# A change to a kernel

A Trainium2 kernel in Tile. Each change is traced through the code before it is run; then its result is given, and at the end why.

## The inputs

From the reference program:

~~~python
D_MODEL = 1024
BATCH = 1
SEQ = 512
DEPTH = 1
CHUNK = 64
Q_BLOCK = 128
MEM_LEN = 256
MIX_WIDTH = D_MODEL
FOX_WIDTH = MIX_WIDTH // 2
FOX_HEAD_DIM = 64
FOX_HEADS = FOX_WIDTH // FOX_HEAD_DIM
GLA_WIDTH = MIX_WIDTH - FOX_WIDTH
GLA_HEADS = 4
GLA_VALUE_DIM = GLA_WIDTH // GLA_HEADS
GLA_KEY_DIM = GLA_VALUE_DIM // 2
GLA_KEY_WIDTH = GLA_HEADS * GLA_KEY_DIM
GLA_GATE_RANK = 16
GLA_TAU = 16.0
XATTN_HEADS = 4
XATTN_HEAD_DIM = D_MODEL // XATTN_HEADS
D_FF = 4 * D_MODEL
EPS = 1e-6
IN_SIZES = (FOX_WIDTH, FOX_WIDTH, FOX_WIDTH, FOX_HEADS,
            GLA_KEY_WIDTH, GLA_KEY_WIDTH, GLA_WIDTH, GLA_GATE_RANK, GLA_WIDTH)
IN_WIDTH = sum(IN_SIZES)
HEAD_DIM = 64
DA_HEADS = 8
DA_V_DIM = 2 * HEAD_DIM
NSA_HEADS = 16
NSA_GROUPS = 2
NSA_HPG = NSA_HEADS // NSA_GROUPS
CMP_BLOCK = 32
CMP_STRIDE = 16
CMP_HIDDEN = 256
SLC_BLOCK = 64
SLC_TOPN = 16
WIN = 512
SLC_Q_BLOCK = 64
D_FF_2 = 2816
ROPE_THETA = 10000.0
NEG_INF = -1e30
FORCE_SCORE = 1e9
NSA_GATE_W = 3 * NSA_HEADS
def setup_inputs(seed=0):
    out = dict(first_inputs(seed))
    for name, value in second_inputs(seed + 1).items():
        if name != "x":
            out[name + "_2"] = value
    return out
def setup_inputs(seed=0):
    import zlib
    import numpy as np
    out = dict(_drawn_inputs(seed))
    spreads = {}
    factors = {'norm_mix_g': 2.891,
     'fox_b_f': 3.05,
     'fox_q_norm_g': 8.0,
     'fox_k_norm_g': 8.0,
     'gla_b_gate': 8.0,
     'gla_out_norm_g': 6.88,
     'norm_xattn_g': 8.0,
     'norm_mem_g': 8.0,
     'xattn_q_norm_g': 8.0,
     'xattn_k_norm_g': 8.0,
     'norm_mlp_g': 3.374,
     'ffn1_norm_2': 4.391,
     'mix_norm_2': 3.837,
     'da_head_norm_2': 35.056,
     'cmp_pos_2': 24.956,
     'ffn2_norm_2': 13.514}
    for name, (base, spread) in spreads.items():
        noise = np.random.default_rng([zlib.crc32(name.encode()), seed]).standard_normal(out[name].shape)
        drawn = base * np.exp(spread * noise) if base else spread * noise
        out[name] = __import__('jax').numpy.asarray(drawn.astype(out[name].dtype))
    for name, factor in factors.items():
        out[name] = (out[name] * factor).astype(out[name].dtype)
    return out
~~~

## The kernel

This version passes the check below. Parts that the changes do not touch are left out, as marked.

~~~python
from contextlib import ExitStack
import numpy as np
import concourse.bass as bass
import concourse.bacc as bacc
import concourse.tile as tile
from concourse import mybir
from concourse.bass_utils import run_bass_kernel_spmd
F32 = mybir.dt.float32
F32R = mybir.dt.float32r
BF16 = mybir.dt.bfloat16
I32 = mybir.dt.int32
AF = mybir.ActivationFunctionType
OP = mybir.AluOpType
AX = mybir.AxisListType
S = 512
D = 1024
ML = 256
EPS = 1e-6
FF2 = 2816
NEG = -1e30
GCOLS = {}
_c = 0
# ... lines 23 to 27 left out
NGC = _c
SMALLPAD = 16
# ... lines 30 to 33 left out
    wait = [None, None]
# ... lines 35 to 38 left out
        wait[i] = None
# ... lines 40 to 48 left out
LATER = "later"
def both(*gens):
    live = [[g, 1] for i, g in enumerate(gens) if g is not None]
    while live:
        for x in list(live):
            for _ in range(x[1]):
                try:
                    v = next(x[0])
                except StopIteration:
                    live.remove(x)
                    break
                if v is not LATER:
                    yield v
# ... lines 62 to 64 left out
    more = True
# ... lines 66 to 83 left out
def flush(g):
    for v in g:
        assert not callable(v) or v()
class Lines:
    def __init__(self, pool):
        self.pool = pool
    def tile(self, shape, dtype, name, **kw):
        step = 64 if dtype == BF16 else 32
        n = int(np.prod(shape[1:]))
        if n % step == 0:
            return self.pool.tile(shape, dtype, name=name, **kw)
        assert len(shape) == 2
        return self.pool.tile([shape[0], -(-n // step) * step], dtype, name=name, **kw)[:, :n]
class Net:
# ... lines 98 to 113 left out
    def ps(self, name="lin"):
        return self.psum[name].tile([128, 512], F32, name=name)
    def mm(self, out, lhsT, rhs, start, stop, **kw):
        self.nc.tensor.matmul(out, lhsT, rhs, start=start, stop=stop, **kw)
    def tt(self, out, in0, in1, op):
        self.nc.vector.tensor_tensor(out, in0, in1, op=op)
    def stt(self, out, in0, scalar, in1, op0, op1):
        self.nc.vector.scalar_tensor_tensor(out, in0, scalar, in1, op0=op0, op1=op1)
    def act(self, out, in_, func, **kw):
        self.nc.scalar.activation(out, in_, func, **kw)
    def lo(self, out, full, hi):
        self.tt(out, full, hi.bitcast(F32), OP.subtract)
    def T(self, tag, p=128, n=512):
        return self.tmp.tile([128, 512], F32, name="t" + tag, bufs=self.tb.get(tag, 2))[:p, :n]
    def R(self, n=512):
        return self.tmp.tile([128, 512], F32R, name="r", bufs=3)[:, :n]
    def split(self, src, pool, tag, n=512, hring=False, lring=False):
        hi = self.R(n) if hring else pool.tile([128, n], F32R, name=tag + "h")
        lo = self.R(n) if lring else pool.tile([128, n], F32R, name=tag + "l")
        self.act(hi, src, AF.Copy)
        self.lo(lo, src, hi)
        return hi, lo
    def gcol(self, name, i=0):
        return self.gc[:, GCOLS[name][0] + i:GCOLS[name][0] + i + 1]
    def wsub(self, ap, keep=None):
        _, kt, n = ap.shape
        raw = self.wraw.tile([128, 1024], F32, name="wraw")
# ... lines 141 to 143 left out
        for c in range(0, kt * n, step):
            m = min(step, kt * n - c)
            if keep:
                self.kept += 1
                t = keep.tile([128, 2, m], F32R, name=f"wk{self.kept}")
            else:
                t = self.wspl.tile([128, 2, 512], F32R, name="wspl")
# ... lines 151 to 157 left out
        ps = self.ps(bank)
# ... lines 159 to 173 left out
    def nat(self, w, X, ntok, evac, W=None):
        W = W or self.wsub(w[0]) + self.wsub(w[1])
# ... lines 176 to 187 left out
    def rsqrt(self, ps, m, d, eps=None):
        if m <= 8:
            v, r, t, o = (self.small.tile([128, 8], F32, name="rq" + x, bufs=2)[:, :m] for x in "vrto")
# ... lines 191 to 202 left out
    def token_rsqrt(self, sqs, n, d, sel):
        c = sel.shape[1]
        m = n // 128
        ps = self.ps("tr")
        for z, sq in enumerate(sqs):
            for i in range(m):
                self.mm(ps[:, i * c:(i + 1) * c], sq[:, i * 128:(i + 1) * 128], sel, z + i == 0,
                        z == len(sqs) - 1 and i == m - 1, skip_group_check=True)
        return self.rsqrt(ps[:, :m * c], m * c, d)
    def spread(self, r, n):
        ps = self.ps("tr")
        m = n // 128
        parts = self.small.tile([128, 2, 4], F32R, name="spr", bufs=2)
        self.act(parts[:, 0, :m], r, AF.Copy)
        self.lo(parts[:, 1, :m], r, parts[:, 0, :m])
        for i in range(m):
            for z in range(2):
                self.mm(ps[:, i * 128:(i + 1) * 128], parts[:, z, i:i + 1].to_broadcast([128, 128]), self.identr,
                        z == 0, z == 1)
        return ps[:, :n]
    def parts(self, h, g, k, n, pool):
        hi = pool.tile([128, n], F32R, name=f"x{k}h")
        lo = pool.tile([128, n], F32R, name=f"x{k}l")
        self.act(hi, h[k], AF.Copy, scale=self.gcol(g, k))
        self.stt(lo, h[k], self.gcol(g, k), hi.bitcast(F32), OP.mult, OP.subtract)
        return hi, lo
    def norm(self, h, g, n=S, pool=None, spool=None, X=None):
# ... lines 230 to 232 left out
        X = X or []
# ... lines 234 to 242 left out
        rb = spool.tile([128, n], F32, name="rstdb")
        self.act(rb, self.spread(rs, n), AF.Copy)
        rn = self.small.tile([128, n // 128], F32, name="rstdn", bufs=1) if spool is self.stat \
            else spool.tile([128, n // 128], F32, name="rstdn")
        self.nc.vector.tensor_copy(rn, rs)
        return X, rb, rn
    def out_proj(self, w, Y, scale=None, banks=("lin",)):
        for j in range(8):
            ps = yield from self.lin(w[j], Y, bank=banks[j % len(banks)])
            if scale is None:
                self.tt(self.h[j], ps, self.h[j], OP.add)
            else:
                self.stt(self.h[j], ps, scale, self.h[j], OP.mult, OP.add)
    def exps(self, ps, dst, rs):
        nm = self.small.tile([128, 1], F32, name="nm")
        self.nc.vector.tensor_reduce(nm, ps, axis=AX.X, op=OP.max, negate=True)
        self.act(dst, ps, AF.Exp, bias=nm, accum_out=rs)
    def softmax(self, ps, dst, factor=None):
        rs = self.small.tile([128, 1], F32, name="rs")
        self.exps(ps, dst, rs)
        ri = self.small.tile([128, 1], F32, name="ri")
        self.nc.vector.reciprocal(ri, rs)
        self.nc.gpsimd.tensor_scalar(dst, dst, ri, 1.0 if factor is None else factor, op0=OP.mult, op1=OP.mult)
    def causal(self, ps, qb):
        n = (qb + 1) * 128
        self.mm(ps[:, qb * 128:n], self.identb, self.maskb, False, True)
    @staticmethod
    def po(qb):
        return 128 * (qb * (qb + 1) // 2)
    def pt(self, P, kbs):
        ps = self.ps("tr")
        at, n = {}, 0
        for kb in kbs:
            at[kb] = n
            for qb in range(kb, 4):
                self.nc.tensor.transpose(ps[:, n:n + 128], P(qb, kb) if callable(P) else
                                         P[:, self.po(qb) + kb * 128:self.po(qb) + (kb + 1) * 128], self.ident)
                n += 128
        hi = self.ptp.tile([128, n], F32R, name=f"pth{kbs[0]}")
        lo = self.ptp.tile([128, n], F32R, name=f"ptl{kbs[0]}")
        self.act(hi, ps[:, :n], AF.Copy)
        self.lo(lo, ps[:, :n], hi)
        return at, (hi, lo), n // 128
# ... lines 286 to 302 left out
    def move(self, dst, src, q="lo"):
        self.q[q].dma_start(dst.bitcast(F32), src.bitcast(F32))
    def stacks(self, hi, lo, pool):
        U = pool.tile([128, 2, 512], F32R, name="qu")
        self.move(U[0:64, 0], hi[0:64], "hi")
        self.move(U[64:128, 0], lo[0:64])
        self.move(U[0:64, 1], lo[64:128])
        self.move(U[64:128, 1], hi[64:128], "hi")
        return U
    def dup(self, t, U, q="lo"):
        for j in range(2):
            for r in range(2):
                self.move(U[r * 64:(r + 1) * 64, j], t[j * 64:(j + 1) * 64], q)
        return U
    def fold(self, ps, dst):
        t = self.T("b", 64, 512)
        self.act(t, ps[64:128], AF.Copy)
        self.tt(dst, ps[0:64], t, OP.add)
    def head_tiles(self, w, X, rn, pool, gate, done, W=None):
        raw = pool.tile([128, 4, 256], F32, name="hraw", bufs=2)
        ss = self.small.tile([128, 16], F32, name="hss", bufs=2)
        def evac(i, ps):
            self.act(raw[:, i], ps, AF.Copy)
            sq = self.T("b")[:, :256]
            self.act(sq, ps, AF.Square)
            self.nc.vector.tensor_reduce(ss[:, 4 * i:4 * i + 4], sq.rearrange("p (h d) -> p h d", h=4),
                                         axis=AX.X, op=OP.add)
        yield from self.nat(w, X, 4, evac, W)
        yield LATER
# ... lines 332 to 340 left out
        for t in range(2):
            while not gate(t):
                yield lambda: gate(t)
            ps = self.ps("tr")
            for i in range(4):
                self.nc.tensor.transpose(ps[:, i * 128:(i + 1) * 128], raw[:, i, t * 128:(t + 1) * 128], self.ident)
            yield 4 * 109
            done(t, ps)
    def scaled_split(self, ps, gain, hi, lo):
        self.act(hi, ps, AF.Copy, scale=gain)
        self.stt(lo, ps, gain, hi.bitcast(F32), OP.mult, OP.subtract)
    def rope(self, src, dst):
        sw = self.T("b")
        for q in range(4):
            self.q["rope"].dma_start(sw[q * 32:(q + 1) * 32], src[(q ^ 1) * 32:(q ^ 1) * 32 + 32])
        self.tt(dst, src, self.cost, OP.mult)
        yield LATER
        self.nc.gpsimd.tensor_tensor(sw, sw, self.sint, op=OP.mult)
        self.tt(dst, dst, sw, OP.add)
    def nat_parts(self, ps, scale, hi, lo):
        self.act(hi, ps, AF.Copy, scale=scale)
        self.stt(lo, ps, scale, hi.bitcast(F32), OP.mult, OP.subtract)
    def run(self):
        tc, nc, a = self.tc, self.nc, self.a
        with ExitStack() as ctx:
            def pool(name, bufs, c=ctx, side=None):
                kw = {"side": side} if side else {}
                return Lines(c.enter_context(tc.tile_pool(name=name, bufs=bufs, **kw)))
            def psum(c, **kw):
                self.psum = {k: c.enter_context(tc.tile_pool(name="ps" + k, bufs=b, space=bass.MemoryType.PSUM))
                             for k, b in kw.items()}
            attn = dict(lin=3, s=2, tr=2, o=1)
            dense = dict(lin=6, tr=2)
            self.newpool = pool
            self.newpsum = psum
# ... lines 376 to 379 left out
            self.small = ctx.enter_context(tc.tile_pool(name="small", bufs=8))
            self.small.tile([128, SMALLPAD], F32, name="fill", bufs=1)
            self.stat = pool("stat", 1)
            self.spill = ctx.enter_context(tc.tile_pool(name="spill", bufs=1, space=bass.MemoryType.DRAM))
            hctx = ExitStack()
            ctx.enter_context(tc.tile_pool(name="top", bufs=1, side="right")).tile([128, 24], F32, name="top")
# ... lines 386 to 412 left out
    def stage(self, name):
        for k in range(8):
            self.dbg(f"h_{name}", self.h[k], k)
    def setup(self):
        nc, a = self.nc, self.a
        self.ones = self.const.tile([128, 128], F32, name="ones")
        nc.vector.memset(self.ones, 1.0)
        self.gc = self.const.tile([128, NGC + 11], F32, name="gc")
# ... lines 421 to 425 left out
        for k in range(8):
            if k == 1:
                self.miscw = self.wsub(a["t_misc"][0])
            t = self.hp.tile([128, S], F32, name=f"h{k}")
            nc.sync.dma_start(t, a["xT"][k])
            self.h.append(t)
        self.ident = self.const.tile([128, 128], F32, name="ident")
        nc.gpsimd.dma_start(self.ident, a["ident"])
        self.identr = self.const.tile([128, 128], F32R, name="identr")
        nc.gpsimd.tensor_copy(self.identr, self.ident)
        self.mhalf = self.const.tile([128, 32], F32, name="mhalf")
        nc.vector.memset(self.mhalf, -0.5)
    def warm(self, n):
        for _ in range(n):
            self.mm(self.ps("tr")[:, :128], self.ones, self.ones, True, True)
    def late_setup(self):
        nc, a = self.nc, self.a
        self.identb = self.const.tile([128, 128], BF16, name="identb")
        nc.gpsimd.tensor_copy(self.identb, self.ident)
        self.maskb = self.const.tile([128, 128], BF16, name="maskb")
        m = self.T("b")[:, :128]
# ... lines 447 to 453 left out
    def mixer(self):
# ... lines 455 to 457 left out
        X = [self.parts(self.h, "mix", k, S, self.xp) for k in range(8)]
# ... lines 459 to 468 left out
        Y = [None] * 8
# ... lines 470 to 476 left out
            def fill():
                yield from self.fox_in(X, rb, rn, p1, p2, y, gates, first, self.gla_proj(0, X, rb, rn, p0))
# ... lines 479 to 483 left out
            def fill():
                yield from self.gla_proj(1, X, rb, rn, p1)
                yield from self.gla_gate(X, rb, p1)
# ... lines 487 to 490 left out
        with ExitStack() as c:
            rp = self.newpool("memraw", 1, c)
            mem = []
            for k in range(8):
                t = rp.tile([128, ML], F32, name=f"mem{k}")
# ... lines 496 to 501 left out
    def rowsel(self, pool, **kw):
        sel = pool.tile([128, 8], F32R, name="sel", **kw)
        raw = self.wraw.tile([128, 1024], F32, name="wraw")[:, :8]
        self.nc.sync.dma_start(raw, self.a["foxsel"])
        self.act(sel, raw, AF.Copy)
        return sel
    def log_sigmoids(self, srcs):
# ... lines 509 to 514 left out
        for e, (src, bias, rows) in zip(es, srcs):
            m = self.T("b")[rows]
            self.act(e, e, AF.Ln, bias=1.0)
            self.nc.vector.tensor_scalar(m, src, bias, 0.0, op0=OP.add, op1=OP.min)
            self.tt(m, m, e, OP.subtract)
            yield m
    def fox_in(self, X, rb, rn, p1, p2, y, gate, first, other):
        nc, a = self.nc, self.a
        r8 = slice(0, 8)
        def gates():
            mt = p1.tile([64, 512], F32, name="misc")
            self.tt(mt, gate[:64], rb[:64], OP.mult)
            yield LATER
            g2 = self.tmp.tile([64, 256], F32, name="g2", bufs=1)
            nc.sync.dma_start(g2[32:64], a["gate2"])
            srcs = [(mt[0:8], self.gcol("bf")[0:8], r8)]
            for i in range(2):
                ps = self.ps("s")
                self.mm(ps, g2[32:64, i * 128:(i + 1) * 128], mt[32:64], True, True)
                srcs.append((ps, self.gcol("bgate", i), slice(0, 128)))
            ls = self.log_sigmoids(srcs)
            c = self.T("a")
            on = self.T("a", 8)
            nc.vector.memset(on, 1.0)
            nc.vector.tensor_tensor_scan(c[r8], on, next(ls), 0.0, op0=OP.mult, op1=OP.add)
            cm = p1.tile([128, 512], F32R, name="cm")
            nc.vector.memset(cm.bitcast(F32), 0.0)
            self.act(cm[0:8], c[r8], AF.Copy)
            self.lo(cm[32:40], c[r8], cm[0:8])
            self.foxc = (cm, self.rowsel(self.small, bufs=1))
# ... lines 545 to 547 left out
            for i in range(2):
                cs = y.tile([128, 512], F32, name=f"cs{i}")
                nc.vector.tensor_tensor_scan(cs, rs, next(ls), 0.0, op0=OP.mult, op1=OP.add)
                self.cs.append(cs)
            yield 2 * 858
        V = p1.tile([128, 4, 8, 2, 64], F32R, name="foxv")
        self.foxv = V
        K = {}
        def key(g):
            def done(t, ps):
                kh, kl = self.R(), self.R()
                self.scaled_split(ps, self.gcol("foxk"), kh, kl)
                K[2 * g + t] = [self.dup(z, p2.tile([128, 2, 512], F32R, name=n), q)
                                for z, n, q in ((kh, "kd", "hi"), (kl, "kl", "lo"))]
            yield from self.head_tiles(a["n_fqk"][2 + g], X, rn, p1, lambda t: self.foxs >= 2 * (2 * g + t) - 2, done,
                                       None if g else first)
        def query(g):
            def done(t, ps):
                qh, ql = self.R(), self.R()
                self.scaled_split(ps, self.gx[:, 0:1], qh, ql)
                self.foxp[2 * g + t] = (*K[2 * g + t], self.stacks(qh, ql, p2))
            yield from self.head_tiles(a["n_fqk"][g], X, rn, p1, lambda t: self.foxs >= 2 * (2 * g + t) - 2, done)
        def value(g):
            def evac(i, ps):
                p = ps.rearrange("p (h d) -> p h d", h=4)
                self.nat_parts(p, rn[:, i:i + 1], V[:, i, 4 * g:4 * g + 4, 0, :], V[:, i, 4 * g:4 * g + 4, 1, :])
            yield from self.nat(a["n_fv"][g], X, 4, evac)
            self.foxvok[g] = True
        yield from pipe([key(0), gates(), query(0), value(0), other, key(1), query(1), value(1)])
    def fox_scores(self, h, P):
# ... lines 578 to 581 left out
        KD, KL, U = self.foxp[t]
        cm, sel = self.foxc
        for qb in range(4):
            n = (qb + 1) * 128
            q = slice(qb * 128, n)
            ps = self.ps("s")
            self.mm(ps[:, :n], U[:, j, q], KD[:, j, :n], True, False)
# ... lines 589 to 593 left out
    def fox(self, Y, y, p2):
        yt = {}
        def tail(h, P):
            t, j = divmod(h, 2)
            while not self.foxvok[t // 2]:
                yield lambda: self.foxvok[t // 2]
            o = self.ps("o")
            yield from self.av(o, P, lambda kb: [(self.foxv[:, kb, h], 0), (self.foxv[:, kb, h], 1)], True, True)
            if j == 0:
                yt[t] = p2.tile([128, 512], F32, name="yt", bufs=1)
            self.fold(o, yt[t][64 * j:64 * j + 64])
            if j:
                self.dbg("fox", yt[t], t)
                Y[t] = self.split(yt[t], y, f"y{t}")
        prev = None
        for h in range(8):
            P = p2.tile([128, 1280], F32, name="P")
# ... lines 611 to 613 left out
    def gla_proj(self, i, X, rb, rn, p1):
# ... lines 615 to 617 left out
        ps = yield from self.lin(a["t_gqk"][i], X)
        q = p1.tile([128, 512], F32, name=f"gq{i}")
# ... lines 620 to 624 left out
        ps = yield from self.lin(a["t_gqk"][2 + i], X)
# ... lines 626 to 629 left out
        k2 = p1.tile([128, 512], F32, name=f"gk{i}")
        self.tt(k2, k, e, OP.mult)
        G["kd"][i] = k2
        dd = self.small.tile([128, 8], F32, name=f"gdc{i}", bufs=1)
# ... lines 634 to 638 left out
        self.tt(k, k, e, OP.mult)
        ps = self.ps("tr")
        for t in range(4):
            nc.tensor.transpose(ps[:, t * 128:(t + 1) * 128], k[:, t * 128:(t + 1) * 128], self.ident)
        yield 4 * 109
        kk = p1.tile([128, 4, 128], F32, name=f"gkn{i}")
        nc.vector.tensor_copy(kk, ps.rearrange("p (t c) -> p t c", t=4))
        G["kn"][i] = kk
        V = p1.tile([128, 4, 256], F32, name=f"glav{i}")
        def evac(z, ps):
            self.act(V[:, z], ps, AF.Copy, scale=rn[:, z:z + 1])
        yield from self.nat(a["n_gv"][i], X, 4, evac)
        G["v"][i] = V
    def gla_gate(self, X, rb, p1):
        a, G = self.a, self.G
        for h in range(4):
            ps = yield from self.lin(a["t_gr"][h], X)
            g = p1.tile([128, 512], F32, name=f"gr{h}")
            self.tt(g, ps, rb, OP.mult)
            self.act(g, g, AF.Silu)
            G["gr"][h] = g
    def gla(self, Y, y, p1, p2):
        nc, a = self.nc, self.a
        mk = p1.tile([128, 4, 128], I32, name="glamask")
        nc.sync.dma_start(mk, a["glamask"])
        G = self.G
        for i in range(2):
# ... lines 666 to 668 left out
            qz = p2.tile([128, 2, 512], F32, name="gqz")
            kz = p2.tile([128, 4, 2, 128], F32, name="gkz")
            for j in range(2):
                r, z = (slice(64 * x, 64 * x + 64) for x in (j, 1 - j))
                nc.gpsimd.memset(qz[z, j], 0.0)
                nc.gpsimd.tensor_copy(qz[r, j], qd[r])
                nc.gpsimd.memset(kz[z, :, j], 0.0)
                nc.gpsimd.tensor_copy(kz[r, :, j], kn[r])
            sp = p1.tile([128, 8, 128], F32, name=f"gsp{i}")
            nc.vector.memset(sp[:, 0], 0.0)
            A = []
            for j in range(2):
                ps = self.ps("s")
                for t in range(4):
                    s = slice(t * 128, (t + 1) * 128)
                    self.mm(ps[:, s], kd[:, s], qz[:, j, s], True, True)
                At = p2.tile([128, 4, 128], F32, name="gA")
# ... lines 686 to 689 left out
            for n in range(7):
                ds = self.ps("s")
                self.mm(ds[:, :256], kz[:, n // 2, n % 2], V[:, n // 2], True, True)
                for j in range(2):
                    r = slice(64 * j, 64 * j + 64)
                    self.stt(sp[r, n + 1], sp[r, n], dc[r, n:n + 1], ds[r, 128 * j:128 * j + 128], OP.mult, OP.add)
                yield 2 * 214
            for j in range(2):
                h = 2 * i + j
                o = self.ps("o")
                for t in range(4):
                    s = slice(t * 128, (t + 1) * 128)
                    self.mm(o[:, s], V[:, t, j * 128:(j + 1) * 128], A[j][:, t], t == 0, False, skip_group_check=True)
                    for n in (2 * t, 2 * t + 1):
                        if n:
                            cc = slice(n * 64, n * 64 + 64)
                            self.mm(o[:, cc], sp[:, n], qz[:, j, cc], False, n == 7, skip_group_check=True)
                    yield 3 * 214
                og = p2.tile([128, 512], F32, name="go")
# ... lines 709 to 720 left out
    def xattn(self):
# ... lines 722 to 726 left out
        KK, VV, Q = [None] * 4, [None] * 4, [None] * 4
        X, rb, _ = self.norm(self.h, "xat")
        Y = [None] * 8
        def norm256(ws, X, rb, n, gains, tag):
            qs, sqs = [], []
            for w in ws:
# ... lines 733 to 738 left out
                sqs.append(sq)
            nc.gpsimd.tensor_tensor(sqs[0], sqs[0], sqs[1], op=OP.add)
            sqs = sqs[:1]
            yield LATER
# ... lines 743 to 752 left out
        def key(h):
            KK[h] = yield from norm256([a["t_xk"][2 * h + i] for i in range(2)], M, mrb, ML,
                                       [self.gcol("xk", i) for i in range(2)], "k")
        def value(h):
            V = p2.tile([128, 2, 2, 256], F32R, name="xv")
            def evac(i, ps):
                self.nat_parts(ps, mrn[:, i:i + 1], V[:, i, 0], V[:, i, 1])
            yield from self.nat(a["n_xv"][h], M, 2, evac)
            VV[h] = V
        def query(h):
            Q[h] = yield from norm256([a["t_xq"][2 * h + i] for i in range(2)], X, rb, S,
                                      [self.gx[:, 1 + i:2 + i] for i in range(2)], "q")
        def proj():
            yield from pipe([f(h) for h in range(4) for f in (key, value, query)])
        def scores(h, P):
# ... lines 768 to 770 left out
            for qb in range(4):
                q = slice(qb * 128, qb * 128 + 128)
                ps = self.ps("s")
                for i in range(2):
# ... lines 775 to 779 left out
        def tail(h, P):
            V = VV[h]
            pt = []
            for m in range(2):
                ps = self.ps("tr")
                for qb in range(4):
                    nc.tensor.transpose(ps[:, qb * 128:(qb + 1) * 128], P[:, qb, m * 128:(m + 1) * 128], self.ident)
                hi = self.ptp.tile([128, 512], F32R, name="pth", bufs=2)
                lo = self.ptp.tile([128, 512], F32R, name="ptl", bufs=2)
                self.act(hi, ps, AF.Copy)
                self.lo(lo, ps, hi)
                pt.append((hi, lo))
# ... lines 792 to 801 left out
        def main():
            prev = None
            for h in range(4):
                P = p2.tile([128, 4, 256], F32, name="xP")
                yield from both(scores(h, P), prev)
                prev = tail(h, P)
            yield from prev
        def fill():
            yield from proj()
            yield from self.out_proj(a["t_xo"], Y)
        weave(main(), fill(), 3)
        self.memctx.close()
    def mlp(self):
# ... lines 815 to 817 left out
        def go():
            for half in range(2):
                U = []
                for i in range(16):
                    ps = yield from self.lin(a["t_m1"][16 * half + i], X)
                    t = self.T("a")
                    self.stt(t, ps, 0.0, rb, OP.max, OP.mult)
                    self.act(t, t, AF.Square)
                    U.append(self.split(t, up, f"u{i}"))
                yield from self.out_proj([a["t_m2"][j][:, 16 * half:16 * half + 16] for j in range(8)], U)
        flush(go())
    def swiglu(self, g, w1, w3, w2, last=False):
# ... lines 830 to 832 left out
        def go():
            for half in range(2):
                U = []
# ... lines 836 to 848 left out
    def ffn1(self):
        self.swiglu("f1", "t_f1a", "t_f1b", "t_f1c")
    def ffn2(self):
        self.swiglu("f2", "t_f2a", "t_f2b", "t_f2c", True)
    def mix2(self, hctx, densepsum):
        nc, a = self.nc, self.a
        hd = self.spill.tile([8, 128, S], F32, name="hspill")
        YD, YN = [None] * 8, [None] * 8
        GA = [None] * 8
        with ExitStack() as r0:
            with ExitStack() as l0:
                z = None
                with ExitStack() as r1:
                    with ExitStack() as l1:
                        rp = self.newpool("rope", 1, l1)
                        self.cost = rp.tile([128, 512], F32, name="cost")
                        nc.sync.dma_start(self.cost, a["cosT"])
                        self.sint = rp.tile([128, 512], F32, name="sint")
                        nc.sync.dma_start(self.sint, a["sinT"])
                        self.ptp = self.newpool("ptp", 1, l1)
                        with ExitStack() as c:
                            self.newpsum(c, lin=3, s=2, tr=2, o=1)
                            self.tmp = self.tmpn
                            X, rb, rn = self.norm(self.h, "mix2")
# ... lines 873 to 881 left out
                            self.cpos = n1.tile([128, 32], F32, name="cpos")
# ... lines 883 to 895 left out
                                def ready(t):
                                    h = int(t[1])
                                    return {"k": self.das >= h - 1, "q": self.das >= h - 1 and f"k{h}" not in seq,
                                            "v": self.dat >= 2 * h, "p": True, "n": True}[t[0]] \
                                        and (t not in last or not any(x in seq for x in ("k7", "q7", "v3")))
# ... lines 901 to 918 left out
                        with ExitStack() as c:
                            self.newpsum(c, lin=1, s=3, tr=3, o=1)
                            n2 = self.newpool("ns2", 2, c)
                            G = [None] * 8
                            ng = 2
                            def keep(to, w, j, name):
                                ps = yield from self.lin(w[j], X)
                                to[j] = z.tile([128, 512], F32, name=f"{name}{j}")
                                self.tt(to[j], ps, rb, OP.mult)
                            def order():
                                more = [keep(GA, a["t_ga"], j, "ga") for j in range(8)]
                                more += [keep(G, a["t_gb"], j, "mg") for j in range(ng)]
                                t = 2
                                while t < 8 or more:
                                    if t < 8 and self.nst >= 2 * (t - 1) or not more:
                                        yield self.nsa_q(t, X, rb, nq)
                                        t += 1
                                    else:
                                        yield more.pop(0)
                            def fill():
                                yield from pipe(order())
# ... lines 940 to 945 left out
                        zero = z.tile([128, 1], F32, name="zero")
                        nc.vector.tensor_scalar(zero, YN[7][:, 0:1], 0.0, 0.0, op0=OP.max, op1=OP.min)
                        zp = self.newpool("zp", 1, l1, "right")
                        for j in range(ng, 8):
                            G[j] = zp.tile([128, 512], F32, name=f"mg{j}")
                        def merge():
                            Z = []
# ... lines 953 to 965 left out
                            Z = [self.split(t, zp, f"z{k}") for k, t in enumerate(YN)]
                            for j in range(8):
                                ps = yield from self.lin(a["t_pns"][j], Z)
                                self.tt(G[j], ps, G[j], OP.mult)
                                self.tt(G[j], G[j], GA[j], OP.add)
                        flush(merge())
                        GX = [self.split(m, self.xp, f"x{j}") for j, m in enumerate(G)]
        self.hp = self.newpool("hp2", 1, self.hctx, "right")
        self.h = [self.hp.tile([128, S], F32, name=f"h{k}") for k in range(8)]
# ... lines 975 to 978 left out
    def da_key(self, h, X, rb, p2):
        while self.das < h - 1:
            yield lambda: self.das >= h - 1
        ps = yield from self.lin(self.a["t_kda"][h], X)
        k0 = self.T("a")
        self.tt(k0, ps, rb, OP.mult)
        k1 = self.T("c")
        yield from self.rope(k0, k1)
        z = self.split(k1, p2, "k", hring=True, lring=True)
        self.dak[h] = [self.dup(t, p2.tile([128, 2, 512], F32R, name=n), q)
                       for t, n, q in zip(z, ("kd", "kl"), ("hi", "lo"))]
    def da_query(self, h, X, rb, p2):
        ps = yield from self.lin(self.a["t_qda"][h], X)
        q0 = self.T("a")
        self.stt(q0, ps, 0.125, rb, OP.mult, OP.mult)
        q1 = self.T("c")
        yield from self.rope(q0, q1)
        qh, ql = self.split(q1, p2, "q", hring=True, lring=True)
        self.dap[h] = (*self.dak[h], self.stacks(qh, ql, p2))
    def da_value(self, pair, X, rn, p1):
        while self.dat < 2 * pair:
            yield lambda: self.dat >= 2 * pair
        V = []
        def evac(i, ps):
            v = p1.tile([128, 2, 256], F32R, name="dav", bufs=5)
            self.nat_parts(ps, rn[:, i:i + 1], v[:, 0], v[:, 1])
            V.append(v)
        yield from self.nat(self.a["n_vda"][pair], X, 4, evac)
        self.dav[pair] = V
    def da(self, Y, y, p1, p2):
        nc, a = self.nc, self.a
        S0 = self.S0 = y.tile([128, 32], F32, name="das")
# ... lines 1011 to 1015 left out
        ls = p1.tile([128, 3], F32, name="lams")
        nl = ls[:, 2:3]
        ls = ls[:, 0:2]
        nc.vector.tensor_reduce(ls, pr, axis=AX.X, op=OP.add)
        self.act(ls, ls, AF.Exp)
        self.tt(nl, ls[:, 1:2], ls[:, 0:1], OP.subtract)
        nc.vector.tensor_scalar(nl, nl, -LAM0, None, op0=OP.add)
        def scores(h, A):
            while self.dap[h] is None:
                yield lambda: self.dap[h] is not None
            KD, KL, U = self.dap[h]
            for qb in range(4):
                n = (qb + 1) * 128
                q = slice(qb * 128, n)
                Aq = A[:, self.po(qb):self.po(qb) + n]
                for j in range(2):
# ... lines 1032 to 1038 left out
                    else:
                        P = p2.tile([128, 512], F32, name="P1")[:, :n]
                        s1 = self.small.tile([128, 1], F32, name="rs")
                        self.exps(ps[:, :n], P, s1)
                        c = self.small.tile([128, 1], F32, name="ri")
                        nc.vector.reciprocal(c, s1)
                        nc.vector.tensor_scalar(c, c, nl, s0, op0=OP.mult, op1=OP.mult)
                    yield 2 * max(n, 256) / 2.4 + 56
                self.stt(Aq, P, c, Aq, OP.mult, OP.add)
            self.das = h + 1
        def tail(h, A):
            pair, hh = divmod(h, 2)
            while self.dav[pair] is None:
                yield lambda: self.dav[pair] is not None
            V = self.dav[pair]
            o = self.ps("o")
            dv = slice(hh * 128, hh * 128 + 128)
            yield from self.av(o, A, lambda kb: [(V[kb][:, 0, dv], 0), (V[kb][:, 0, dv], 1), (V[kb][:, 1, dv], 0)],
                               True, True)
            Y[h] = y.tile([128, 512], F32, name=f"y{h}")
            self.act(Y[h], o, AF.Copy)
            self.dat = h + 1
        prev = None
        for h in range(8):
            A = p2.tile([128, 1280], F32, name="P")
# ... lines 1064 to 1066 left out
    def da_norm(self, Y, Z, p):
        nc = self.nc
        self.stt(self.S0, self.S0, EPS, self.S0, OP.mult, OP.mult)
        sums = self.ps("tr")
        sel = self.rowsel(p)
        rows = p.tile([128, 512], F32R, name="rows")
# ... lines 1073 to 1082 left out
        yield
        ps = self.ps("tr")
        for i in range(4):
            nc.tensor.transpose(ps[:8, i * 128:(i + 1) * 128], r[:, 8 * i:8 * i + 8], self.ident)
        self.act(rows[0:8], ps[:8], AF.Copy)
        self.lo(rows[32:40], ps[:8], rows[0:8])
        yield
        for h in range(8):
            ps = self.ps("tr")
            self.mm(ps, sel[:, h:h + 1].to_broadcast([128, 128]), rows, True, True)
            z = self.T("a")
# ... lines 1094 to 1096 left out
    def nsa_key(self, b, X, rb, p1):
        ps = yield from self.lin(self.a["t_c4"][2 + b], X)
        k0 = self.T("a")
        self.tt(k0, ps, rb, OP.mult)
        k1 = self.T("c")
        yield from self.rope(k0, k1)
        kh, kl = self.split(k1, None, "k", hring=True, lring=True)
        if "kb" not in self.N:
            self.N["kb"] = [p1.tile([128, 2, 2, 512], F32R, name="kb" + x) for x in "hl"]
        for U, t, q in zip(self.N["kb"], (kh, kl), ("hi", "lo")):
            self.dup(t, U[:, b], q)
    def nsa_gates(self, X, rb, p1):
        nc, a = self.nc, self.a
        cmask = p1.tile([128, 4, 2, 32], BF16, name="cmask")
        raw = self.wraw.tile([128, 1024], F32, name="wraw")
        nc.sync.dma_start(raw[:, :256], a["cmask"])
        nc.vector.tensor_copy(cmask, raw[:, :256].rearrange("p (a b c) -> p a b c", a=4, b=2))
        cval = p1.tile([128, 4], F32, name="cval")
        nc.sync.dma_start(cval, a["cval"])
        ps = yield from self.lin(a["t_gns"][0], X, m=48)
        gT = self.T("a", 48)
        self.tt(gT, ps[:48], rb[:48], OP.mult)
        ps = self.ps("tr")
        for i in range(4):
            nc.tensor.transpose(ps[:, i * 48:(i + 1) * 48], gT[:, i * 128:(i + 1) * 128], self.ident[:48, :48])
        gate = p1.tile([128, 4, 16, 3], F32, name="gate")
        g2 = gate.rearrange("p a b c -> p (a b c)")
        nc.vector.tensor_scalar(g2, ps[:, :192], -80.0, None, op0=OP.max)
        self.act(g2, g2, AF.Exp, scale=-1.0)
        nc.vector.tensor_scalar(g2, g2, 1.0, None, op0=OP.add)
        nc.vector.reciprocal(g2, g2)
        gv = p1.tile([128, 4, 16], F32, name="gv")
# ... lines 1129 to 1131 left out
    def nsa_values(self, X, rn, p1):
        V = p1.tile([128, 4, 2, 2, 2, 64], F32R, name="nsv")
        def evac(i, ps):
            p = ps.rearrange("p (b g d) -> p b g d", b=2, g=2)
            for b in range(2):
                self.nat_parts(p[:, b], rn[:, i:i + 1], V[:, i, b, :, 0, :], V[:, i, b, :, 1, :])
        yield from self.nat(self.a["n_vsw"][0], X, 4, evac)
        self.N["v"] = V
    def nsa_q(self, t, X, rb, p2):
        while self.nst < 2 * (t - 1):
            yield lambda: self.nst >= 2 * (t - 1)
        ps = yield from self.lin(self.a["t_qn"][t], X)
        qc = p2.tile([128, 512], F32, name="qc")
        self.stt(qc, ps, 0.125, rb, OP.mult, OP.mult)
        q1 = self.T("c")
        yield from self.rope(qc, q1)
        qh, ql = self.split(q1, None, "q", hring=True, lring=True)
        self.nq[t] = (qc, self.stacks(qh, ql, p2))
    def nsa(self, Y, z, p1, p2):
# ... lines 1151 to 1153 left out
        def cmp_scores(t):
# ... lines 1155 to 1159 left out
            for qb in range(4):
                q = slice(qb * 128, qb * 128 + 128)
                self.mm(ps[:, qb * 64:qb * 64 + 64], qc[:, q], kcT[:, g], qb == 0, False, skip_group_check=True)
            self.mm(ps[:, :256], self.identb, cmask.rearrange("p a b c -> p (a b c)"), False, True,
                    skip_group_check=True)
            c8 = ps[:, :256].rearrange("p (a c) -> p a c", c=32)
            m8 = self.small.tile([128, 8], F32, name="m8", bufs=2)
            nc.vector.tensor_reduce(m8, c8, axis=AX.X, op=OP.max)
            Pc = p2.tile([128, 8, 2, 32], F32, name="Pc", bufs=1)
# ... lines 1169 to 1171 left out
            s8 = self.small.tile([128, 8], F32, name="s8", bufs=2)
            nc.vector.tensor_reduce(s8, Pc[:, :, 0], axis=AX.X, op=OP.add)
            nc.vector.reciprocal(s8, s8)
            self.tt(s8.rearrange("p (a b) -> p a b", b=2), s8.rearrange("p (a b) -> p a b", b=2),
# ... lines 1176 to 1180 left out
        def cmp_tail(t):
            Pc = cpt[t]
            ps = self.ps("tr")
            for qb in range(4):
                nc.tensor.transpose(ps[:, qb * 128:(qb + 1) * 128],
                                    Pc[:, 2 * qb:2 * qb + 2].rearrange("p b r c -> p (b r c)"), self.ident)
            ct = p2.tile([128, 512], F32R, name="ct", bufs=1)
            self.act(ct, ps, AF.Copy)
            for r in (slice(32, 64), slice(96, 128)):
                self.lo(ct[r], ps[r], ct[r])
            yield 4 * 109
            cpt[t] = ct
        def scores(h, b, P):
# ... lines 1194 to 1197 left out
            U = self.nq[t][1]
            kh, kl = KB
            if b == 0:
# ... lines 1201 to 1205 left out
                P0 = p2.tile([128, 2, 128], F32, name="P0")
                nm = self.small.tile([128, 2], F32, name="nm2")
                nc.vector.tensor_reduce(nm, p2b, axis=AX.X, op=OP.max, negate=True)
                rs = self.small.tile([128, 2], F32, name="rs2")
                for x in range(2):
                    self.act(P0[:, x], p2b[:, x], AF.Exp, bias=nm[:, x:x + 1], accum_out=rs[:, x:x + 1])
                ri = self.small.tile([128, 2], F32, name="ri2")
# ... lines 1213 to 1218 left out
            for qb in range(1, 4):
                n = (qb + 1) * 128
                q = slice(qb * 128, n)
                ps = self.ps("s")
                self.mm(ps[:, :n], U[:, j, q], kh[:, b, g, :n], True, False)
# ... lines 1224 to 1230 left out
        def tail(h, b, P):
            t, j = divmod(h, 2)
            g = t // 4
            if b == 0:
                if j == 0:
                    yield from cmp_tail(t)
                    Y[t] = z.tile([128, 512], F32, name=f"yn{t}")
# ... lines 1238 to 1241 left out
            def block(qb, kb):
                at = self.po(qb) - 128 + kb * 128
                return P[:, at:at + 128] if qb else P0[:, b]
# ... lines 1245 to 1250 left out
        for h in range(16):
            if h % 2 == 0:
                yield from both(cmp_scores(h // 2), None)
            for b in range(2):
                P = p2.tile([128, 1152], F32, name="P")
# ... lines 1256 to 1260 left out
    def cmp_in(self, i, X, rb, p1):
        nc, a = self.nc, self.a
        p2 = self.tmp
        ps = yield from self.lin(a["t_c4"][i], X)
# ... lines 1265 to 1273 left out
        B = p1.tile([128, 4, 2, 2, 2, 64], F32R, name="nsv")
        B = B.rearrange("p a b c d e -> p (a b c d e)").rearrange("p (k z g n) -> p k z g n", k=16, z=2, g=2)
        pos = self.cpos[:, 16 * i:16 * i + 16]
        for g in range(2):
            v = bass.AP(tensor=sh[g].tensor, offset=sh[g].offset, ap=[list(sh[g].ap[0]), [2, 16], [16, 31]])
            t = self.T("c").rearrange("p (k n) -> p k n", k=16)
            nc.vector.memset(t[:, :, 31:32], 0.0)
            self.tt(t[:, :, 0:31], v, pos[:, :, None].to_broadcast([128, 16, 31]), OP.add)
            self.act(B[:, :, 0, g], t, AF.Copy)
            self.lo(B[:, :, 1, g], t, B[:, :, 0, g])
        self.B[i] = B
    def compress(self, i, p1):
        nc, a = self.nc, self.a
        p2 = self.tmp
        if True:
            w2 = p2.tile([128, 2, 128], F32, name="cw2", bufs=2)
            nc.sync.dma_start(w2, a["cw2"][i])
            for c in range(4):
                W = self.wsub(a["cw1"][i][:, 4 * c:4 * c + 4])
                if c == 0:
                    yield LATER
                    B = self.B[i].rearrange("p k z g n -> p k (z g n)")
                    pc = self.ps()
                for k, (h, l) in enumerate(W):
                    for m in range(2):
                        w, o = slice(128 * m, 128 * m + 128), 128 * m
                        self.mm(pc[:, o:o + 128], h[:, w], B[:, 4 * c + k], c + k + m == 0, False,
                                skip_group_check=True)
                        self.mm(pc[:, o:o + 64], l[:, w], B[:, 4 * c + k, :64], False, c + k == 6,
                                skip_group_check=True)
                yield 8 * 110
            yield LATER
            x = p2.tile([128, 128], F32, name="cx", bufs=1)
            pz = pc[:, :256].rearrange("p (m z n) -> p m z n", m=2, z=2)
            x3 = x.rearrange("p (m n) -> p m n", m=2)
            self.act(x3, pz[:, :, 1], AF.Copy)
            self.tt(x3, pz[:, :, 0], x3, OP.add)
            u = p2.tile([128, 128], F32, name="cu", bufs=1)
            self.tt(u, x, x, OP.mult)
            nc.vector.tensor_scalar(u, u, 0.044715, 1.0, op0=OP.mult, op1=OP.add)
            self.tt(u, u, x, OP.mult)
            nc.vector.tensor_scalar(u, u, -50.0, None, op0=OP.max)
            self.act(u, u, AF.Exp, scale=-2.0 * float(np.sqrt(2.0 / np.pi)))
            nc.vector.tensor_scalar(u, u, 1.0, None, op0=OP.add)
            nc.vector.reciprocal(u, u)
            H = p2.tile([128, 2, 64], F32, name="ch", bufs=1)
            self.tt(H.rearrange("p m n -> p (m n)"), x, u, OP.mult)
            yield LATER
            if i == 0:
                ps = self.ps()
                for m in range(2):
                    self.mm(ps[:, :64], w2[:, m], H[:, m], m == 0, m == 1)
                kc = p1.tile([128, 2, 64], F32, name="kcT")
                nc.vector.memset(kc, 0.0)
                for j in range(2):
# ... lines 1329 to 1331 left out
            else:
                Vc = p1.tile([128, 2, 2, 2, 64], F32R, name="vc")
                nc.gpsimd.memset(Vc.bitcast(F32), 0.0)
                for g in range(2):
                    ps = self.ps()
                    H4 = p2.tile([128, 2, 4, 32], F32, name="cr", bufs=1)
# ... lines 1338 to 1340 left out
                    for j in range(2):
                        r = slice(64 * j, 64 * j + 64)
                        self.act(Vc[r, j, g, 0], ps[r, :64], AF.Copy)
                        self.lo(Vc[r, j, g, 1], ps[r, :64], Vc[r, j, g, 0])
                self.N["vc"] = Vc
            yield 4 * 213
    def out_final(self, w, Y, scale):
# ... lines 1348 to 1352 left out
        hg = [self.xp.tile([128, S], F32R, name=f"x{k}h").bitcast(F32) for k in range(8)]
        def add(j, ps, sl):
            h = self.h[j][:, sl]
            self.stt(h, ps, scale, h, OP.mult, OP.add)
            sq = acc[:, sl] if j == 0 else self.T("b")[:, sl]
            self.act(sq, h, AF.Square)
            if 0 < j < 7:
                self.tt(acc[:, sl], acc[:, sl], sq, OP.add)
            self.act(hg[j][:, sl], h, AF.Copy, scale=self.gcol("fin", j))
            return sq
        def norm(sq, sl, eng=0):
# ... lines 1364 to 1366 left out
            rb = self.T("c")[:, :256]
            self.act(rb, ps, AF.Copy)
            for k in range(8):
                o = hg[k][:, sl]
# ... lines 1371 to 1375 left out
        W = {}
        A, B = slice(0, 256), slice(256, 512)
        for j in range(8):
            if j < 8 - nk:
                ps = yield from self.lin(w[j], Y)
                add(j, ps, slice(0, 512))
                continue
            W[j] = self.wsub(w[j][:, :8], keep) + self.wsub(w[j][:, 8:], keep)
            ps = yield from self.lin(w[j], [(h[:, A], l[:, A]) for h, l in Y], 256, parts=W[j])
            sq = add(j, ps[:, :256], A)
        first = norm(sq, A)
        for j in range(8 - nk, 8):
            ps = yield from self.lin(w[j], [(h[:, B], l[:, B]) for h, l in Y], 256, parts=W[j])
            sq = add(j, ps[:, :256], B)
            next(first, None)
        flush(first)
        flush(norm(sq, B, 1))
LAM0 = 0.8 - 0.6 * float(np.exp(-0.3 * 0))
def _tiles(w):
    k, n = w.shape
    return np.ascontiguousarray(w.reshape(k // 128, 128, n // 128, 128).transpose(2, 1, 0, 3))
def _nat(w):
    return np.ascontiguousarray(w.reshape(2, 4, 128, w.shape[1] // 256, 256).transpose(3, 0, 2, 1, 4))
def _cols(v):
    return v.reshape(-1, 128).T
def _consts():
    f = np.float32
    c = {}
    c["ident"] = np.eye(128, dtype=f)
    i = np.arange(128)
    c["maskneg"] = np.where(i[None, :] <= i[:, None], 0.0, NEG).astype(f)
# ... lines 1407 to 1426 left out
def layout(inputs):
    g = {k: np.asarray(v) for k, v in inputs.items()}
    f = np.float32
    A = _consts()
# ... lines 1431 to 1473 left out
    two = lambda v: np.concatenate([v, v]).reshape(128, 1)
# ... lines 1475 to 1481 left out
def kernel(**inputs):
    A = layout(inputs)
    nc = bacc.Bacc("TRN2", target_bir_lowering=False, num_devices=1)
    aps = {n: nc.dram_tensor("in_" + n, v.shape, mybir.dt.from_np(v.dtype), kind="ExternalInput").ap()
           for n, v in A.items()}
    aps["out"] = nc.dram_tensor("outT", (8, 128, S), F32, kind="ExternalOutput").ap()
    with tile.TileContext(nc, schedule_with_timeline_sim=True) as tc:
        Net(tc, aps).run()
    r = run_bass_kernel_spmd(nc, [{"in_" + n: v for n, v in A.items()}], core_ids=[0])
    return np.ascontiguousarray(r.results[0]["outT"].reshape(D, S).T).reshape(1, S, D)
~~~

## The check

Each version is built for the chip and then run in the instruction-level simulator with its race detector on. The run must end, and the outputs must be finite and agree with the reference within bounds. A version can fail by a data race, a semaphore race, a deadlock, NaN or inf, wrong values, a read of memory that it has not written, or a refusal by the build. The simulator fills memory that was never written with NaN and refuses most reads of bytes that still belong to an earlier tile. Tile gives a tile its slot at its first write; tiles of one tag take their slots in the order in which the code first writes them, while other ready work may be reordered; a deadlock over slots is found when the kernel is built.

## Change 1, to the kernel above

~~~diff
--- before.py
+++ after.py
@@ -1295,19 +1295,19 @@
                     B = self.B[i].rearrange("p k z g n -> p k (z g n)")
                     pc = self.ps()
                 for k, (h, l) in enumerate(W):
-                    for m in range(2):
-                        w, o = slice(128 * m, 128 * m + 128), 128 * m
-                        self.mm(pc[:, o:o + 128], h[:, w], B[:, 4 * c + k], c + k + m == 0, False,
-                                skip_group_check=True)
-                        self.mm(pc[:, o:o + 64], l[:, w], B[:, 4 * c + k, :64], False, c + k == 6,
-                                skip_group_check=True)
-                yield 8 * 110
+                    self.mm(pc[:, :256], B[:, 4 * c + k], h, c + k == 0, False)
+                    self.mm(pc[:, :256], B[:, 4 * c + k], l, False, c + k == 6)
+                yield 8 * 120
+            xs = self.T("b")[:, :256]
+            self.act(xs, pc[:, :256], AF.Copy)
             yield LATER
+            px = self.ps("tr")
+            for m in range(2):
+                for z in range(2):
+                    r = slice(64 * z, 64 * z + 64)
+                    self.mm(px[:, 64 * m:64 * m + 64], xs[r, 128 * m:128 * m + 128], self.ident[r, r], z == 0, z == 1)
             x = p2.tile([128, 128], F32, name="cx", bufs=1)
-            pz = pc[:, :256].rearrange("p (m z n) -> p m z n", m=2, z=2)
-            x3 = x.rearrange("p (m n) -> p m n", m=2)
-            self.act(x3, pz[:, :, 1], AF.Copy)
-            self.tt(x3, pz[:, :, 0], x3, OP.add)
+            self.act(x, px[:, :128], AF.Copy)
             u = p2.tile([128, 128], F32, name="cu", bufs=1)
             self.tt(u, x, x, OP.mult)
             nc.vector.tensor_scalar(u, u, 0.044715, 1.0, op0=OP.mult, op1=OP.add)
~~~

### Trace

**1. The diff in order.**
- Hunk a: two matmuls per (c, k, m) become two per (c, k). `B[:, 4 * c + k]` is now the stationary operand and `h` or `l` moves. The output is `pc[:, :256]`, in a bank of tag "lin".
- Hunk b: the yield constant goes from 8 * 110 to 8 * 120.
- Hunk c: `xs = self.T("b")[:, :256]` is a new tile of tag "tb", written by ScalarE from `pc`, before the LATER yield.
- Hunk d: `px = self.ps("tr")` is a new PSUM tile. It takes four matmuls over partition halves `r` of `xs` and `self.ident`.
- Hunk e: the `pz`/`x3` copy and add go; `x` is now one ScalarE copy of `px[:, :128]`.

**2. Shapes of the first product.** `a["cw1"][i][:, 4 * c:4 * c + 4]` gives `W` four (h, l) pairs. The old slices `h[:, w]` with w up to 256 show that h is [128, 256]. `B` viewed as "p k (z g n)" has 2 * 2 * 32 = 128 columns per k. TensorE computes lhsT.T @ rhs, so `pc[:, :256]` has K = 128, M = 128 rows (z, g, n) and N = 256 hidden units. That is 1024 bytes, half of one bank. Both operands are float32r, as before. Legal.

**3. Accumulation flags of `pc`.** At c = 0, k = 0 the h matmul has start = True and the l matmul False. At c = 1, k = 2 the sum is 3, so neither flag is set. At c = 3, k = 3 the sum is 6, reached only there, so the final l matmul stops. One start covers all 256 columns, and the group is one plain region, so dropping `skip_group_check` leaves nothing partial. The old l product used only `[:64]` of B. The new one adds the l times lo term, a small correction in the accurate direction. Values stay right.

**4. Is every byte of B written?** In `cmp_in`, `t[:, :, 31:32]` gets a memset, `t[:, :, 0:31]` the add, and both z halves are filled by `self.act(B[:, :, 0, g], t, AF.Copy)` and `self.lo(B[:, :, 1, g], ...)` for g = 0, 1. All 128 columns hold data.

**5. `xs`.** Rows 0 to 63 hold the z = 0 sums and rows 64 to 127 the z = 1 sums, for 256 hidden units. ScalarE may read PSUM and write SBUF. `self.act(xs, pc[:, :256], AF.Copy)` writes all 128 partitions and 256 columns before any reader. Could another generator take the slot across LATER? Tile holds the slot until all accessors, the px matmuls included, are done, so there is no stale read. A slot deadlock would need two more "tb" tiles and then a dependent "tr" tile to be coded between. `pipe`, `tb` and parts of `cmp_in` are left out, so that stays open but has no printed support. `rope` likewise holds `sw = self.T("b")` over a LATER.

**6. The layout of `px`.** For m = 0, z = 0: r = 0:64, lhsT = `xs[0:64, 0:128]`, rhs = `self.ident[0:64, 0:64]`, a 64 × 64 identity. The output is [128, 64], with hidden unit on partitions and (g, n) on columns. For z = 1: r = 64:128, `self.ident[64:128, 64:128]` is again an identity, so the lo sums are added. For m = 1 the columns are 64:128. `x` as (m n) with n = 64 matches, so the copy of `px[:, :128]` is what `u` and `H` expect. Values are as intended if the four matmuls execute one after the other. The m = 1 start clears bits over the bank, but by then m = 0 needs no further addition in program order.

**7. Do the four matmuls execute one after the other?** Each has K = 64. The first reads SBUF partitions 0 to 63, so it sits on row groups 0 and 1 of the array. The second reads 64 to 127, so it sits on row groups 2 and 3. The Trainium skill's TensorE page says that the row position follows the operands' start partition, and that matmuls on different row groups run concurrently, starting a few nanoseconds apart. The order over m, z is rows 0, 64, 0, 64.

All four write one tile, `px`, hence one 2 KiB bank, on all 128 partitions, so all four quadrants coincide. The z pair even targets the same 64 columns, with the second adding to what the first wrote.

The skill's PSUM page states that different row tiles may not access the same bank at the same time, that software must synchronise them, and that such writes into one bank × quadrant raise the collision error at four or more fp32 columns. Here each has 64 columns.

**8. Does anything order them?** Both are on the tensor queue. Tile adds waits between engines, but between two TensorE instructions only queue order holds, and that is enough except across row tiles, which is this case. Could completion order save it? Matmuls complete in program order, but that does not stop their writes overlapping in time. No semaphore or copy stands between z = 0 and z = 1 in the loop: the body is the single `self.mm(...)` line. The suspicion holds.

**9. Does printed code elsewhere mix row tiles in one bank?** `gla` pads with `nc.gpsimd.memset(qz[z, j], 0.0)` so that its matmuls use all 128 partitions. `stacks` and `dup` fill both halves of U and KD. The gate matmul uses `g2[32:64]`, a single row tile writing its own "s" tile. So `px` is the first printed place where two row tiles share a bank.

**10. The remaining places.** `x` is a ScalarE read of `px` after its four writers, a cross-engine dependency that Tile guards. `pc` now has one reader, the `xs` copy. The "tr" pool is present wherever `newpsum` is printed with `tr=2` or `tr=3`. `ident` is written in `setup`, well before. The yield constant changes only interleaving weights.

**11. Weighing.** Arithmetic, shapes, flags and written bytes come out right. What stands is the pair of row tiles at partitions 0 and 64 writing one bank back to back with no wait, on every schedule that issues them adjacently. The forecast is a PSUM bank conflict between those matmuls, reported as a race. What remains uncertain is whether the detector models row tiles for two writes on one queue; a slot deadlock over "tb" is a distant second.

Verdict before the run: it fails with a data race (chance of passing: 24 in 100).

### Result

The version failed with a data race.

~~~text
PsumBankConflict: PSUM bank conflict (core 0): PE WRITE(tr_11219) and the earlier PE WRITE(tr_11219) both use PSUM bank 6, partitions 0-31, and nothing orders them: the earlier instruction is PE instruction #6345 and engine PE is only synchronized with PE instructions through #6338. PSUM collision: two Tensor Engine matmuls from different row tiles (stationary operands at SBUF partitions 0 and 64, tiling mode 64x128) write the same PSUM bank quadrant (partitions 0-127 and 0-127) without ordering. The PE array runs different row tiles of one tiling mode concurrently; on trn2 this is NRT error 1004 (PSUM_COLLISION) at 4 or more fp32 columns per matmul and silently wrong sums at 1-2 columns.
Prior Instruction I-11220 :  PE Matmult wait:S[Activation_49]>=924 out=[dt.float32@tr_11219_set:[[512, 128], [1, 64]]] in=[dt.float32@ident_109_set:[[128, 64], [1, 64]], dt.float32@tb_11158_set:[[512, 64], [1, 128]]] start_tensor_calc=True stop_tensor_calc=False tile_size=(64, 128) tile_position=(0, 0) 
Current Instruction I-11221 :  PE Matmult out=[dt.float32@tr_11219_set:[[512, 128], [1, 64]]] in=[dt.float32@ident_109_set+8256:[[128, 64], [1, 64]], dt.float32@tb_11158_set+32768:[[512, 64], [1, 128]]] start_tensor_calc=False stop_tensor_calc=True tile_size=(64, 128) tile_position=(64, 0) 
~~~

## Trying a fix

Steps 7 and 8 found this fault. The message names it on `tr_11219`, PSUM bank 6: I-11220 at tile position (0, 0), I-11221 at (64, 0), both 64x128. A repair can give both z products one row tile; selecting z by identity columns does so. No other printed place shares the slip.

~~~diff
--- before.py
+++ after.py
@@ -1306,5 +1306,5 @@
                 for z in range(2):
                     r = slice(64 * z, 64 * z + 64)
-                    self.mm(px[:, 64 * m:64 * m + 64], xs[r, 128 * m:128 * m + 128], self.ident[r, r], z == 0, z == 1)
+                    self.mm(px[:, 64 * m:64 * m + 64], xs[:, 128 * m:128 * m + 128], self.ident[:, r], z == 0, z == 1)
             x = p2.tile([128, 128], F32, name="cx", bufs=1)
             self.act(x, px[:, :128], AF.Copy)
~~~

All four products now contract over 128 partitions in one row tile, so queue order suffices for the bank. Column block r of `self.ident` is zero outside rows r, so each product picks one half and the pair still sums them; the other rows add finite values times zero. No tile or space is added. The remaining risk is the "tb" slot held by `xs` across LATER, or a later fault that the race hid. Passing is likely. Chance of passing: 87 in 100.

The patched version passed the check.

The run confirms that no two row tiles share the bank of `px` any more, and that `xs` held across LATER brings no slot deadlock; the patched version was not run on a chip. The patch cures the fault: the sum over z stays in PSUM. Half of each contraction now multiplies zeros. Other hunks were not tested alone.

## Why change 1 failed

The rule that decides stands in the Trainium skill's PSUM page: different row tiles of one tiling mode may not write one bank × quadrant unordered; and, by the Tile page, queue order does not separate them. Before the change these lines were protected because the hi and lo sums in `pc` were written with full-height operands, and they were added afterwards by VectorE. A chip would be harmed: the page measures error 1004 from four fp32 columns per matmul up, and these matmuls are wider.

The trace in hindsight. Steps 7 and 8 decided it, and both hold.

Step 11's doubt whether the detector models row tiles on one queue is settled: it does. Step 5's doubt about a slot deadlock over "tb" rested on the left-out `pipe` and parts of `cmp_in`. The failing version was built and ran as far as the conflict, so Tile found no such deadlock. The patched version keeps `xs` over the same LATER and is free of it too. Steps 2 to 4, on the shapes and flags of `pc` and the written columns of `B`, concern lines that the patched version keeps.

To carry over. Where matmuls that contract over fewer than 128 partitions write one PSUM bank, check the stationary operands' start partitions: different row tiles of one tiling mode writing one bank × quadrant need ordering beyond queue order.
